# A change to a kernel

A Trainium2 kernel in Tile. Each change is traced through the code before it is run; then its result is given, and at the end why.

## The inputs

From the reference program:

~~~python
D_MODEL = 2048
BATCH = 1
SEQ = 256
DEPTH = 1
MLA_HEADS = 8
QK_NOPE = 128
QK_ROPE = 64
V_HEAD = 128
Q_LORA = 512
KV_LORA = 512
ROPE_THETA = 10000.0
Q_BLOCK = 128
GDN_HEADS = 8
GDN_DK = 128
GDN_DV = 128
CONV_WIDTH = 4
CHUNK = 64
GDN_QK = GDN_HEADS * GDN_DK
GDN_V = GDN_HEADS * GDN_DV
CONV_CH = 2 * GDN_QK + GDN_V
D_FF = ((8 * D_MODEL // 3 + 255) // 256) * 256
EPS = 1e-6
IN_SIZES = (Q_LORA, KV_LORA, QK_ROPE, GDN_QK, GDN_QK, GDN_V, GDN_V, GDN_HEADS, GDN_HEADS, 2 * D_MODEL)
IN_WIDTH = Q_LORA + KV_LORA + QK_ROPE + 2 * GDN_QK + 2 * GDN_V + 2 * GDN_HEADS + 2 * D_MODEL
GRID_W = 64
MIX_WIDTH = D_MODEL
CONV_WIDTH_2 = MIX_WIDTH // 2
NA_HEADS = 16
NA_HEAD_DIM = (MIX_WIDTH - CONV_WIDTH_2) // NA_HEADS
NA_WIDTH = NA_HEADS * NA_HEAD_DIM
CONV_KERNEL = 31
WIN_ROWS_MAX = 8
WIN_COLS = 16
D_FF_2 = 4 * D_MODEL
IN_COLS = 2 * CONV_WIDTH_2 + 3 * NA_WIDTH
RMS_EPS = 1e-6
LN_EPS = 1e-5
NEG_INF = -1e30
_drawn_inputs = setup_inputs
def setup_inputs(seed=0):
    out = dict(first_inputs(seed))
    for name, value in second_inputs(seed + 1).items():
        if name != "x":
            out[name + "_2"] = value
    return out
def setup_inputs(seed=0):
    import zlib
    import numpy as np
    out = dict(_drawn_inputs(seed))
    spreads = {}
    factors = {'b_ada': 4.874,
     'norm_mix': 8.0,
     'norm_ffn': 8.0,
     'q_a_norm': 8.0,
     'kv_a_norm': 8.0,
     'gdn_norm': 8.0,
     'b_dw_2': 4.215,
     'conv_ln_b_2': 7.949,
     'rpb_2': 8.0}
    for name, (base, spread) in spreads.items():
        noise = np.random.default_rng([zlib.crc32(name.encode()), seed]).standard_normal(out[name].shape)
        drawn = base * np.exp(spread * noise) if base else spread * noise
        out[name] = jnp.asarray(drawn.astype(out[name].dtype))
    for name, factor in factors.items():
        out[name] = (out[name] * factor).astype(out[name].dtype)
    return out
~~~

## The kernel

This version passes the check below. Parts that the changes do not touch are left out, as marked.

~~~python
from contextlib import ExitStack
import numpy as np
import concourse.bass as bass
import concourse.tile as tile
from concourse import mybir
F32 = mybir.dt.float32
F32R = mybir.dt.float32r
I32 = mybir.dt.int32
AF = mybir.ActivationFunctionType
ALU = mybir.AluOpType
AX = mybir.AxisListType
P = 128
T = 256
D = 2048
KT = D // P
NH = 8
UNIT = 1024
NS = 2
KGROUPS = ((0,), (1,), (2, 3), (4, 5), (6, 7), (8, 9), (10, 11), (12, 13), (14, 15))
NC = 12
HGROUPS = (range(0, 16), range(16, 32), range(32, 44))
EPS = 1e-6
NEG = -1e30
_VEC = {}
_off = 0
for _n, _w in (("c", 16), ("norm_mix", 16), ("norm_ffn", 16), ("b_ada", 96), ("final_norm", 16),
               ("pre_mix", 16), ("post_mix", 16), ("pre_mlp", 16), ("post_mlp", 16), ("q_a", 4),
               ("kv_a", 4), ("conv_w", 96), ("gdn_norm", 1), ("w_dw", 248), ("b_dw", 8),
               ("ln_g", 8), ("ln_b", 8), ("invf", 1), ("dt", 8), ("alog", 8), ("sel", 1)):
    _VEC[_n] = (_off, _w)
    _off += _w
NVEC = _off
RATE0 = 1.3
NGO = (16, 16, 16, 24)
RATES = (0.7, 0.7, 0.62, 1.8, 0.75, 3.5, 4.2, 2.3)
AHEAD = 2
CONSTS = ("ident", "tri", "rot", "causal")
MASKS = ("id", "lv0t", "lv0", "lv1", "lv2", "lv3", "lv4", "lv5")
def _const_array():
    i = np.arange(P)
    s, c = i[:, None], i[None, :]
    out = {"ident": s == c, "tri": s <= c}
    rot = np.zeros((P, P), np.float32)
    for b in range(0, P, 64):
        for r in range(32):
            rot[b + 32 + r, b + r] = -1.0
            rot[b + r, b + 32 + r] = 1.0
    out["rot"] = rot
    out["causal"] = np.where(c <= s, 0.0, NEG)
    for lv in range(6):
        b = 1 << lv
        out[f"lv{lv}"] = ((s // (2 * b)) == (c // (2 * b))) & ((s // b) % 2 == 0) & ((c // b) % 2 == 1)
    out["lv0t"], out["id"] = out["lv0"].T, out["ident"]
    half = lambda m: np.concatenate([m[:64, :64], m[64:, 64:]], axis=0)
    return np.concatenate([np.asarray(out[n], np.float32) for n in CONSTS]
                          + [np.asarray(half(out[n]), np.float32) for n in MASKS], axis=1)
def _blocks(w, order, width=P, UNIT=UNIT):
    k, n = w.shape
    t = w.reshape(k // P, P, n // width, width)
    ks = np.array([o[0] for o in order])
    cs = np.array([o[1] for o in order])
    per = UNIT // width
    assert len(order) % per == 0
    t = t[ks, :, cs, :].reshape(len(order) // per, per, P, width)
    return np.ascontiguousarray(t.transpose(0, 2, 1, 3)).reshape(len(order) // per, P, UNIT)
def _cols(v):
    return np.ascontiguousarray(v.reshape(-1, P).T)
def layout(I):
    I = {k: np.asarray(v) for k, v in I.items()}
    A = {}
    A["x"] = np.ascontiguousarray(I["x"][0].T.reshape(KT // 2, 2, P, T).transpose(0, 2, 1, 3)).reshape(KT // 2, P, 2 * T)
    A["pos"] = np.ascontiguousarray(np.broadcast_to(I["positions"][0][None, :], (P, T)))
    invf = (np.float32(1.0) / np.power(np.float32(10000.0), np.arange(0, 64, 2, dtype=np.float32) / np.float32(64.0)))
    sel = np.zeros((P, 1), np.float32)
    sel[::32] = 1.0
    vec = {
        "c": _cols(I["c"][0]), "norm_mix": _cols(I["norm_mix"][0]), "norm_ffn": _cols(I["norm_ffn"][0]),
        "b_ada": _cols(I["b_ada"][0]), "final_norm": _cols(I["final_norm"]),
        "pre_mix": _cols(I["pre_mix_g_2"][0]), "post_mix": _cols(I["post_mix_g_2"][0]),
        "pre_mlp": _cols(I["pre_mlp_g_2"][0]), "post_mlp": _cols(I["post_mlp_g_2"][0]),
        "q_a": _cols(I["q_a_norm"][0]), "kv_a": _cols(I["kv_a_norm"][0]),
        "conv_w": I["conv_w"][0].reshape(4, 24, P).transpose(2, 1, 0).reshape(P, 96),
        "gdn_norm": I["gdn_norm"][0].reshape(P, 1),
        "w_dw": I["w_dw_2"][0].reshape(31, 8, P).transpose(2, 1, 0).reshape(P, 248),
        "b_dw": _cols(I["b_dw_2"][0]), "ln_g": _cols(I["conv_ln_g_2"][0]), "ln_b": _cols(I["conv_ln_b_2"][0]),
        "invf": np.tile(invf, 4)[:, None], "dt": np.broadcast_to(I["dt_bias"][0], (P, 8)),
        "alog": np.broadcast_to(I["A_log"][0], (P, 8)), "sel": sel,
    }
    A["vec"] = np.ascontiguousarray(np.concatenate([vec[n] for n in _VEC], axis=1), dtype=np.float32)
    A["const"] = _const_array()
    wa = I["w_ada"][0]
    scsh = lambda o, n: [wa[:, D + o:D + o + n], wa[:, o:o + n]]
    A["adas"] = _blocks(np.concatenate(sum([scsh(P * q, P) for q in range(NS)], []), 1), [(k, q) for q in range(NS) for k in range(KT)], 256)
    pairs = sum([scsh(256 * q, 256) for q in range(NS // 2, 8)], [])
    A["ada0"] = _blocks(np.concatenate(pairs, 1), [(k, q) for q in range(8 - NS // 2) for k in range(KT)], 512, 512)
    A["adaf"] = _blocks(wa[:, 3 * D:4 * D], [(k, q) for q in range(4) for k in range(KT)], 512)
    A["ada1"] = _blocks(np.concatenate([wa[:, 2 * D:3 * D], wa[:, 4 * D:]], 1), [(k, q) for q in range(12) for k in range(KT)], 512)
    wi = I["w_in"][0]
    first = np.concatenate([wi[:, :1024], wi[:, 4160:5184], wi[:, 5200:]], 1)
    A["wk"] = _blocks(first, [(k, c) for g in KGROUPS for c in range(NC) for k in g], 512)
    parts = [wi[:, 1024:1088], wi[:, 5184:5200], np.zeros((D, 48), np.float32)]
    for h in range(NH):
        for b in (1088, 2112, 3136):
            parts.append(wi[:, b + 128 * h:b + 128 * h + 128])
    A["wq"] = _blocks(np.concatenate(parts, 1), [(k, c) for c in range(25) for k in range(KT)])
    uq = I["w_uq"][0].reshape(512, 8, 192)
    parts = []
    for h in range(0, 8, 2):
        parts += [uq[:, h, 128:], uq[:, h + 1, 128:], uq[:, h, :128], uq[:, h + 1, :128]]
    A["wuq"] = _blocks(np.concatenate(parts, 1), [(k, c) for c in range(12) for k in range(4)])
    ukv = I["w_ukv"][0].reshape(512, 8, 2, 128)
    A["wuk"] = _blocks(ukv[:, :, 0].reshape(512, 1024), [(k, c) for c in range(8) for k in range(4)])
    A["wuv"] = _blocks(ukv[:, :, 1].reshape(512, 1024), [(k, c) for c in range(2) for k in range(4)], 512)
    A["woab"] = _blocks(np.concatenate([I["w_o_mla"][0], I["w_o_gdn"][0]], 0),
                        [(k + 8 * u, c) for u in range(2) for c in range(4) for k in range(8)], 512)
    A["wo"] = _blocks(I["w_o"][0], [(k, c) for k in range(16) for c in range(4)] + [(k, c) for c in range(4, 16) for k in range(16)])
    wgu = I["w_gate_up"][0]
    A["wgu"] = _blocks(wgu, [(k, c + 44 * u) for k in range(KT) for c in range(2) for u in range(2)]
                       + [(k, c + 44 * u) for c in range(2, 44) for u in range(2) for k in range(KT)])
    A["wdn"] = _blocks(I["w_down"][0], [(k, c) for g in HGROUPS for c in range(16) for k in g])
    w2 = I["w_in_2"][0]
    A["wag"] = _blocks(w2[:, :2048], [(k, c + 8 * u) for c in range(8) for u in (1, 0) for k in range(KT)])
# ... lines 123 to 132 left out
    dc = np.clip(w[None] - w[:, None], -15, 15) + 15
    bias = np.where(inside, I["rpb_2"][0][:, dr, dc], np.float32(NEG)).astype(np.float32)
    A["bias"] = np.ascontiguousarray(bias.reshape(16, 2, P, T).transpose(0, 2, 1, 3)).reshape(16, P, 2 * T)
    return A
def emit(nc, tc, st, a):
    V, S, G, PE = nc.vector, nc.scalar, nc.gpsimd, nc.tensor
    sb = st.enter_context(tc.tile_pool(name="sb", bufs=1))
    pp = st.enter_context(tc.tile_pool(name="pp", bufs=1, space=bass.MemoryType.PSUM))
    dr = st.enter_context(tc.tile_pool(name="dr", bufs=1, space=bass.MemoryType.DRAM))
    NB = {"raw": 6, "hi": 3, "lo": 3, "H": 16, "G": 16, "Y": 16, "Z": 2, "zt": 4, "up": 2, "th": 2, "s2": 6, "qk": 2,
          "yi": 2, "kk": 2, "k1": 7, "ca": 2, "tx": 4, "vb": 1, "og": 1, "sa": 2, "ada": 1}
    AS = {"acc": "k1", "rb": "k1", "wT": "k1", "S": "k1", "qe": "k1"}
    cnt = [0]
    def tl(tag, shape=(P, T), dt=F32, bufs=None):
        cnt[0] += 1
        slot = AS.get(tag, tag)
        return sb.tile(list(shape), dt, tag=slot, name=f"{tag}{cnt[0]}", bufs=bufs or NB[slot])
    spare = {}
    def half(tag):
        if tag in spare:
            return spare.pop(tag)
        t = tl(tag, (P, 2 * T))
        spare[tag] = t[:, T:]
        return t[:, :T]
    def sm(n, dt=F32):
        return tl("sm", (P, n), dt, bufs=24)
    PB = {"ps": 4, "ax": 3, "O": 1}
    def ps(tag, n=T):
        cnt[0] += 1
        return pp.tile([P, n], F32, tag=tag, name=f"{tag}{cnt[0]}", bufs=PB[tag])
    def one(name, shape, dt=F32):
        return sb.tile(list(shape), dt, tag=name, name=name, bufs=1)
    vec = one("vec", (P, NVEC))
    S.dma_start(vec, a["vec"])
    const = one("const", (P, P * len(CONSTS) + 64 * len(MASKS)))
    cn = {n: const[:, P * i:P * i + P] for i, n in enumerate(CONSTS)}
    for i, n in enumerate(MASKS):
        cn[n] = const[:, P * len(CONSTS) + 64 * i:P * len(CONSTS) + 64 * i + 64]
    ident = cn["ident"]
    def vc(name, i=0, n=1):
        return vec[:, _VEC[name][0] + i:_VEC[name][0] + i + n]
    ones = one("ones", (P, P))
    G.memset(ones, 1.0)
    filler, credit, rate = [], [0.0], [0.0]
    def pump():
        credit[0] += rate[0]
        while credit[0] >= 1.0:
            credit[0] -= 1.0
            if not step():
                credit[0] = 0.0
    def step():
        while filler:
            try:
                next(filler[0])
                return True
            except StopIteration:
                filler.pop(0)
        return False
    def drain():
        while step():
            pass
    def merge(*gens):
        live = [[0.0, i, gen] for i, gen in enumerate(gens)]
        while live:
            e = min(live, key=lambda e: e[:2])
            try:
                e[0] += next(e[2])
            except StopIteration:
                live.remove(e)
    class Stream:
        def __init__(self, name, width=P, tag="raw"):
            self.src, self.w, self.i, self.u, self.ready, self.tag = a[name], width, UNIT, 0, [], tag
            self.size = a[name].shape[-1]
        def unit(self):
            raw = tl(self.tag, (P, self.size))
            nc.sync.dma_start(raw, self.src[self.u])
            self.u += 1
            return raw
        def ahead(self, n=1):
            for _ in range(n):
                raw = self.unit()
                hi, lo = tl("hi", (P, UNIT), F32R), tl("lo", (P, UNIT), F32R)
                nh = 1
                for i in range(nh):
                    sl = slice(UNIT * i // nh, UNIT * (i + 1) // nh)
                    S.activation(hi[:, sl], raw[:, sl], AF.Copy)
                    V.tensor_tensor(lo[:, sl], raw[:, sl], hi[:, sl].bitcast(F32), op=ALU.subtract)
                self.ready.append((hi, lo))
        def next(self):
            if self.i == UNIT:
                if not self.ready:
                    self.ahead()
                self.hi, self.lo = self.ready.pop(0)
                self.i = 0
                pump()
            sl = slice(self.i, self.i + self.w)
            self.i += self.w
            return self.hi[:, sl], self.lo[:, sl]
    HI, LO = slice(0, T), slice(T, 2 * T)
    def mm(out, stream, x, first, last):
        wh, wl = stream.next()
        PE.matmul(out, wh, x[:, HI], start=first, stop=False)
        PE.matmul(out, wh, x[:, LO], start=False, stop=False)
        PE.matmul(out, wl, x[:, HI], start=False, stop=last)
    turn = {}
    def mm2(out, stream, x, first, last):
        wh, wl = stream.next()
        name = id(out.tensor)
        turn[name] = wide = first or not turn[name]
        if wide:
            PE.matmul(out, wh, x, start=first, stop=False)
        PE.matmul(out[:, LO], wl, x[:, HI], start=False, stop=last and wide)
        if not wide:
            PE.matmul(out, wh, x, start=False, stop=last)
    def proj(out, stream, xs, mm=mm):
        for i, x in enumerate(xs):
            mm(out, stream, x, i == 0, i == len(xs) - 1)
    def proj_g(out, stream, xs, mm=mm):
        for i, x in enumerate(xs):
            mm(out, stream, x, i == 0, i == len(xs) - 1)
            yield 0.35
    def proj_tok_g(outs, stream, xs):
        n = len(xs)
        for i, x in enumerate(xs):
            wh, wl = stream.next()
            for j, out in enumerate(outs):
                h = slice(P * j, P * j + P)
                l = slice(T + P * j, T + P * j + P)
                PE.matmul(out, x[:, h], wh, start=(i == 0), stop=False)
                PE.matmul(out, x[:, h], wl, start=False, stop=False)
                PE.matmul(out, x[:, l], wh, start=False, stop=(i == n - 1))
            yield 1.36
    def proj_tok(outs, stream, xs):
        for _ in proj_tok_g(outs, stream, xs):
            pass
    def split(tag, src, scale=None):
        t = tl(tag, (P, 2 * T), F32R)
        if scale is None:
            S.activation(t[:, HI], src, AF.Copy)
            V.tensor_tensor(t[:, LO], src, t[:, HI].bitcast(F32), op=ALU.subtract)
        else:
            S.activation(t[:, HI], src, AF.Copy, scale=scale)
            V.scalar_tensor_tensor(t[:, LO], src, scale, t[:, HI].bitcast(F32), op0=ALU.mult, op1=ALU.subtract)
        return t
    def newton(src, n, mul, eps):
        v = sm(n)
        if isinstance(eps, float):
            V.tensor_scalar(v, src, mul, eps, op0=ALU.mult, op1=ALU.add)
        else:
            V.scalar_tensor_tensor(v, src, mul, eps, op0=ALU.mult, op1=ALU.add)
        return rsqrt(v, n)
# ... lines 284 to 286 left out
        V.tensor_scalar(i1, v.bitcast(I32), 1, None, op0=ALU.logical_shift_right)
        V.tensor_scalar(y.bitcast(I32), i1, -1, 0x5F1FFFF9, op0=ALU.mult, op1=ALU.add)
        c = 0.703952253
        V.tensor_tensor(t, y, y, op=ALU.mult)
        V.scalar_tensor_tensor(t, t, -c, v, op0=ALU.mult, op1=ALU.mult)
        V.scalar_tensor_tensor(y, t, c * 2.38924456, y, op0=ALU.add, op1=ALU.mult)
        V.tensor_tensor(t, y, y, op=ALU.mult)
        V.tensor_tensor(t, t, v, op=ALU.mult)
        V.tensor_scalar(w, t, 0.375, -1.25, op0=ALU.mult, op1=ALU.add)
        V.tensor_tensor(w, w, t, op=ALU.mult)
        V.scalar_tensor_tensor(y, w, 1.875, y, op0=ALU.add, op1=ALU.mult)
        return y
    class SumSq:
        def __init__(self):
            self.terms = []
        def add(self, src, scale=1.0):
            if len(self.terms) == 2:
                G.tensor_tensor(self.terms[0], self.terms[0], self.terms[1], op=ALU.add)
                self.terms.pop()
            q = tl("th" if self.terms else "acc")
            S.activation(q, src, AF.Square, scale=scale)
            self.terms.append(q)
    def tok_sums(sums):
        p = ps("ax")
        for i, s in enumerate(sums):
            terms = s.terms if isinstance(s, SumSq) else s
            for j in range(2):
                for n, t in enumerate(terms):
                    PE.matmul(p[:, 2 * i + j:2 * i + j + 1], t[:, P * j:P * j + P], ones[:, 0:1],
                              start=(n == 0), stop=(n == len(terms) - 1))
        return p[:, :2 * len(sums)]
    def bcast(out, r):
        for j in range(2):
            PE.transpose(out[:, P * j:P * j + P], r[:, j:j + 1].to_broadcast([P, P]), ident)
    def bcast_ps(r):
        p = ps("ax")
        bcast(p, r)
        return p
    def bcast_sb(r):
        p = ps("ax")
        bcast(p, r)
        t = tl("rb")
        S.activation(t, p, AF.Copy)
        return t
    mv = one("mv", (P, 96))
    cact = one("cact", (P, 16))
    def ada_pe(stream, chunks):
        n = P * len(chunks)
        p = ps("O", n)
        for k in range(0, KT, 4):
# ... lines 337 to 342 left out
            for g in range(4):
                o = n * g % stream.size
                PE.matmul(p[32 * g:32 * g + 32, :], cact[:, k + g:k + g + 1].to_broadcast([P, 32]),
                          w[n * g // stream.size][:, o:o + n], start=(k == 0), stop=(k == KT - 4), tile_position=(0, 32 * g))
        s = tl("ada", (P, n))
        S.activation(s, p, AF.Copy)
        ada_fin(s, chunks, vc("sel"))
        yield
    def ada_dve(stream, chunks):
# ... lines 352 to 363 left out
        yield
        ada_fin(s, chunks, ones[:, 0:1])
        yield
    def ada_fin(s, chunks, rhs):
        q = ps("ax")
        for i in range(len(chunks)):
            PE.matmul(q[:, i:i + 1], s[:, P * i:P * i + P], rhs, start=True, stop=True)
        n = len(chunks) // 2
        for i in (0, n):
            c = chunks[i]
            V.tensor_tensor(mv[:, c:c + n], q[:, i:i + n], vc("b_ada", c, n), op=ALU.add)
    tc_ = sm(16)
    S.activation(tc_, vc("c", 0, 16), AF.Tanh, scale=0.5)
    V.scalar_tensor_tensor(tc_, tc_, 1.0, vc("c", 0, 16), op0=ALU.add, op1=ALU.mult)
    V.tensor_scalar(cact, tc_, 0.5, None, op0=ALU.mult)
    x = []
    acc = None
    for k in range(KT // 2):
# ... lines 382 to 388 left out
        else:
            V.tensor_tensor(acc, acc, s, op=ALU.add)
    S.dma_start(ident, a["const"][:, :P])
    def modulate(src, rb, norm, sc, sh):
        g = sm(1)
        V.scalar_tensor_tensor(g, mv[:, sc:sc + 1], 1.0, norm, op0=ALU.add, op1=ALU.mult)
        t = tl("ca")
        V.scalar_tensor_tensor(t, src, g, rb, op0=ALU.mult, op1=ALU.mult)
        h = tl("H", (P, 2 * T), F32R)
        S.activation(h[:, HI], t, AF.Identity, bias=mv[:, sh:sh + 1])
        V.scalar_tensor_tensor(h[:, LO], t, mv[:, sh:sh + 1], h[:, HI].bitcast(F32), op0=ALU.add, op1=ALU.subtract)
        return h
    adas, ada0, wk = Stream("adas"), Stream("ada0", tag="Y"), Stream("wk", 512)
    h = []
    def ada_group(ks):
        if ks[0] < NS:
            for k in ks:
                yield from ada_pe(adas, [16 + k, k])
        else:
            for k in ks[::2]:
                yield from ada_pe(ada0, [16 + k, 17 + k, k, k + 1])
        for k in ks:
            h.append(modulate(x[k], rb, vc("norm_mix", k), 16 + k, k))
    start = ada_group(KGROUPS[0])
    rb = bcast_sb(newton(tok_sums([[acc[:, :T], acc[:, T:]]]), 2, 1.0 / D, EPS))
    filler.append(start)
    ltok = [[tl(n, (P, 512)) for n in c] for c in (("kk", "kk"), ("vb", "Z"))]
    ztok = [[tl("zt", (P, 512)) for _ in range(2)] for _ in range(2)]
    gtok = [[tl("G", (P, 512)) for _ in range(2)] for _ in range(8)]
    gkept = [[dr.tile([P, 512], F32, tag=f"g{c}{j}", name=f"gkept{c}{j}", bufs=1) for j in range(2)] for c in range(8)]
    accs = ltok + ztok + gtok
    lsq = sm(4)
    for gi, ks in enumerate(KGROUPS):
        drain()
        if gi + 1 < len(KGROUPS):
            nx = KGROUPS[gi + 1]
            filler.append(ada_group(nx))
            rate[0] = (4 * len(nx) if nx[0] < NS else 2 * len(nx)) / (6 * len(ks)) * RATE0
        for c in range(NC):
            if gi == 0 and c == 4:
                S.dma_start(const[:, P:], a["const"][:, P:])
            outs = [ps("ps", 512) for _ in range(2)]
            proj_tok(outs, wk, [h[k] for k in ks])
            for j in range(2):
                d = accs[c][j]
                if gi == 0:
                    S.activation(d, outs[j], AF.Copy)
                else:
                    V.tensor_tensor(d, outs[j], d, op=ALU.add)
                if gi < len(KGROUPS) - 1:
                    continue
                if c < 2:
                    t = tl("og", (P, 512))
                    S.activation(t, d, AF.Square, accum_out=lsq[:, 2 * c + j:2 * c + j + 1])
                elif c < 4:
                    t = tl("og", (P, 512))
                    S.activation(t, d, AF.Tanh, scale=0.5)
                    V.scalar_tensor_tensor(d, t, 1.0, d, op0=ALU.add, op1=ALU.mult)
                else:
                    S.activation(d, d, AF.Tanh, scale=0.5)
                    S.dma_start(gkept[c - 4][j], d)
    drain()
    ada1, adaf = Stream("ada1"), Stream("adaf")
    for q in range(4):
        filler.append(ada_dve(ada1, [32 + 4 * q + i for i in range(4)]))
    for q in range(4):
        filler.append(ada_dve(adaf, [48 + 4 * q + i for i in range(4)]))
    for q in range(4):
        filler.append(ada_dve(ada1, [64 + 4 * q + i for i in range(4)]))
    rate[0] = RATES[0]
    wq = Stream("wq")
    pm = ps("ps")
    proj(pm, wq, h)
    mz = tl("Z", (P, 512))
    misc = mz[:, :T]
    S.activation(misc, pm, AF.Copy)
    pt = ps("ax")
    for j in range(2):
        PE.transpose(pt[:, P * j:P * j + P], misc[:, P * j:P * j + P], ident)
    lg = one("lg", (P, 2, 16))
    V.tensor_copy(lg, pt.rearrange("p (j c) -> p j c", j=2)[:, :, 64:80])
    beta, g, ab, nb, ex, u, ln = [one(n, (P, 2, 8)) for n in ("beta", "g", "ab", "nb", "ex", "u", "ln")]
    S.activation(beta, lg[:, :, 0:8], AF.Tanh, scale=0.5)
    V.tensor_scalar(beta, beta, 0.5, 0.5, op0=ALU.mult, op1=ALU.add)
    V.tensor_tensor(g, lg[:, :, 8:16], vc("dt", 0, 8)[:, None, :].to_broadcast([P, 2, 8]), op=ALU.add)
    V.tensor_scalar(nb, g, -1.0, None, op0=ALU.mult)
    V.tensor_tensor(ab, g, nb, op=ALU.max)
    S.activation(ex, ab, AF.Exp, scale=-1.0)
    V.tensor_scalar(u, ex, 1.0, None, op0=ALU.add)
    S.activation(ln, u, AF.Ln)
    V.scalar_tensor_tensor(nb, u, -1.0, ex, op0=ALU.add, op1=ALU.subtract)
    V.reciprocal(ab, u)
    V.tensor_tensor(nb, nb, ab, op=ALU.mult)
    V.tensor_tensor(ln, ln, nb, op=ALU.subtract)
    V.scalar_tensor_tensor(g, g, 0.0, ln, op0=ALU.max, op1=ALU.add)
    ea = sm(8)
    S.activation(ea, vc("alog", 0, 8), AF.Exp)
    V.tensor_scalar(ea, ea, -1.0, None, op0=ALU.mult)
    V.tensor_tensor(g, g, ea[:, None, :].to_broadcast([P, 2, 8]), op=ALU.mult)
    pg = ps("ax")
    PE.matmul(pg[:, 0:16], cn["tri"], g.rearrange("p j c -> p (j c)"), start=True, stop=True)
    PE.matmul(pg[:, 16:32], ones, g.rearrange("p j c -> p (j c)"), start=True, stop=True)
    cum, kdf, bef = [one(n, (P, 2, 8)) for n in ("cum", "kdf", "bef")]
    f16 = lambda t: t.rearrange("p j c -> p (j c)")
    V.tensor_copy(f16(cum), pg[:, 0:16])
    V.tensor_tensor(f16(kdf), pg[:, 16:32], f16(cum), op=ALU.subtract)
    S.activation(kdf, kdf, AF.Exp)
    S.activation(bef, cum, AF.Exp)
    V.tensor_tensor(bef, bef, beta, op=ALU.mult)
    hb, ncum = one("hb", (P, 2, 8)), one("ncum", (P, 2, 8))
    V.tensor_scalar(ncum, cum, -1.0, None, op0=ALU.mult)
    V.tensor_scalar(hb, beta, 0.5, None, op0=ALU.mult)
    yb = []
    HALF = (slice(0, P), slice(P, T))
    R2 = (slice(0, 64), slice(64, P))
    AJ = [(i, j) for i in range(2) for j in range(2)]
    gn = one("gn", (P, 1))
    V.tensor_scalar(gn, vc("gdn_norm"), 0.5, None, op0=ALU.mult)
    def by_head(t, hp):
        return t[:, :, 2 * hp:2 * hp + 2].rearrange("p j a -> p a j")
    def conv4(c, out):
        p = ps("ps", 2 * T)
        yield from proj_g(p, wq, h, mm2)
        t = tl("th")
        S.activation(t, p[:, LO], AF.Copy)
        up = tl("up", (P, T + 32))
        G.memset(up[:, 0:3], 0.0)
        V.tensor_tensor(up[:, 3:3 + T], p[:, HI], t, op=ALU.add)
        y = tl("s2")
        S.activation(y, up[:, 3:3 + T], AF.Copy, scale=vc("conv_w", 4 * c + 3))
        for i in range(3):
            V.scalar_tensor_tensor(y, up[:, i:i + T], vc("conv_w", 4 * c + i), y, op0=ALU.mult, op1=ALU.add)
        t = tl("th")
        S.activation(t, y, AF.Tanh, scale=0.5)
        v3 = lambda q: q.rearrange("p (j c) -> p j c", j=2)
        V.scalar_tensor_tensor(out, v3(t), 1.0, v3(y), op0=ALU.add, op1=ALU.mult)
    W = one("wide", (P, 2, 2, P))
    G.memset(W, 0.0)
    W4 = W.rearrange("p a j c -> p (a j) c")
    held = {}
    def pair_in(hp):
        kq, v2 = tl("raw", (P, 2, 2, 2, P)), tl("G", (P, 2, 2, P))
        held[hp] = kq, v2
        for i in range(2):
            hd = 2 * hp + i
            yield from conv4(hd, kq[:, i, :, 1, :])
            yield from conv4(8 + hd, kq[:, i, :, 0, :])
            yield from conv4(16 + hd, v2[:, i])
    def pair_mid(hp):
        kq, v2 = held[hp]
        L, aT, qe = tl("G", (P, 2, 2, P)), tl("G", (P, 2, 2, P)), tl("qe", (P, 2, P))
        p = ps("ax", 512).rearrange("p (a j c) -> p a j c", a=2, j=2)
        for i, j in AJ:
            PE.transpose(p[:, i, j], cum[:, j, 2 * hp + i:2 * hp + i + 1].to_broadcast([P, P]), ident)
        S.activation(qe, p[:, :, 1], AF.Exp)
        for i, j in AJ:
            hd = 2 * hp + i
            S.activation(L[:, i, j], p[:, i, j], AF.Relu, bias=ncum[:, j, hd:hd + 1])
            S.activation(aT[:, i, j], p[:, i, j], AF.Relu, bias=cum[:, j, hd:hd + 1], scale=-1.0)
        S.activation(L, L, AF.Exp, scale=-1.0)
        S.activation(aT, aT, AF.Exp, scale=-1.0)
        f4 = lambda t: t.rearrange("p a j c -> p (a j) c")
        G.tensor_tensor(f4(aT), f4(aT), cn["tri"][:, None, :].to_broadcast([P, 4, P]), op=ALU.mult)
        G.tensor_tensor(qe, qe, kq[:, :, 1, 1, :], op=ALU.mult)
        yield 1.0
        ssk, ssq = sm(4), sm(4)
        junk = tl("og", (P, 512))
        pk = ps("ax", 512).rearrange("p (a j c) -> p a j c", a=2, j=2)
        for i, j in AJ:
            PE.transpose(pk[:, i, j], kq[:, i, j, 0, :], ident)
        for n, (i, j) in enumerate(AJ):
            S.activation(junk[:, P * n:P * n + P], pk[:, i, j], AF.Square, accum_out=ssk[:, n:n + 1])
        yield 1.0
        r4 = lambda t: t.rearrange("p (a j) -> p a j", a=2)
        ir, bk, kf = sm(4), sm(4), sm(4)
        V.tensor_scalar(ir, ssk, 4 * EPS, None, op0=ALU.add)
        V.reciprocal(ir, ir)
        V.tensor_tensor(r4(bk), by_head(beta, hp), r4(ir), op=ALU.mult)
        V.tensor_copy(r4(kf)[:, :, 0], by_head(kdf, hp)[:, :, 0])
        V.tensor_tensor(r4(kf)[:, :, 1], by_head(bef, hp)[:, :, 1], r4(ir)[:, :, 1], op=ALU.mult)
        kk = tl("kk", (P, 2, 2, P))
        V.tensor_tensor(f4(kk), f4(pk), kf[:, :, None].to_broadcast([P, 4, P]), op=ALU.mult)
        for i in range(2):
            p = ps("ax", 512).rearrange("p (j w c) -> p j w c", j=2, w=2)
            for j in range(2):
                PE.matmul(p[:, j].rearrange("p w c -> p (w c)"), kq[:, i, j, 0, :],
                          kq[:, i, j].rearrange("p w c -> p (w c)"), start=True, stop=True)
            for j in range(2):
                V.scalar_tensor_tensor(L[:, i, j], p[:, j, 0], bk[:, 2 * i + j:2 * i + j + 1], L[:, i, j], op0=ALU.mult, op1=ALU.mult)
            V.tensor_tensor(aT[:, i], p[:, :, 1], aT[:, i], op=ALU.mult)
            yield 1.0
        Q = [(i, j, b) for i, j in AJ for b in range(2)]
        c64 = lambda b: slice(64 * b, 64 * b + 64)
        def tx():
            t = tl("G", (P, 2, 4, 64))
            return t, t[:, 0].rearrange("p (a j) c -> p a j c", a=2), t[:, 1].rearrange("p (a j) c -> p a j c", a=2)
        def yi():
            t = tl("yi", (P, 4, 64))
            return t, t.rearrange("p (a j) c -> p a j c", a=2)
        p = ps("ax", 512).rearrange("p (a j c) -> p a j c", a=2, j=2)
        for i, j in AJ:
            PE.transpose(p[:, i, j], L[:, i, j], ident)
        TX, Tm, Xm = tx()
        m4 = lambda n, R: cn[n][R, None, :].to_broadcast([64, 4, 64])
        for b, R in enumerate(R2):
            V.tensor_tensor(TX[R, 0], f4(p)[R, :, c64(b)], m4("lv0", R), op=ALU.mult)
            G.tensor_tensor(TX[R, 1], f4(L)[R, :, c64(b)], m4("lv0t", R), op=ALU.mult)
        e8 = TX.rearrange("p w n c -> p (w n) c")
        V.tensor_tensor(e8, cn["id"][:, None, :].to_broadcast([P, 8, 64]), e8, op=ALU.subtract)
        yield 1.0
        for lv in range(1, 6):
            Y, Yv = yi()
            p = ps("ax", T).rearrange("p (a j c) -> p a j c", a=2, j=2)
            for i, j, b in Q:
                R = R2[b]
                PE.matmul(p[R, i, j], L[R, i, j, c64(b)], Tm[R, i, j], start=True, stop=True, tile_position=(64 * b, 64 * b))
            V.tensor_tensor(Y, f4(p), cn[f"lv{lv}"][:, None, :].to_broadcast([P, 4, 64]), op=ALU.mult)
            yield 1.2
            p = ps("ax", 512).rearrange("p (w n c) -> p w n c", w=2, n=4)
            for i, j, b in Q:
                R, n = R2[b], 2 * i + j
                PE.matmul(p[R, 0, n], Xm[R, i, j], Yv[R, i, j], start=True, stop=True, tile_position=(64 * b, 64 * b))
                if lv < 5 or b == 0:
                    PE.matmul(p[R, 1, n], Yv[R, i, j], Xm[R, i, j], start=True, stop=True, tile_position=(64 * b, 64 * b))
            if lv < 5:
                Tn, Tm, Xm = tx()
                V.tensor_tensor(Tn, TX, p, op=ALU.subtract)
                TX = Tn
            else:
                X1, X1v = yi()
                V.tensor_tensor(X1[R2[0]], TX[R2[0], 1], p[R2[0], 1], op=ALU.subtract)
                for b in (1, 0):
                    V.tensor_tensor(W4[R2[b], :, c64(b)], TX[R2[b], 0], p[R2[b], 0], op=ALU.subtract)
            yield 1.2
            if lv == 2:
                pv = ps("ax", 512).rearrange("p (n c) -> p n c", n=4)
                for n, (i, j) in enumerate(AJ):
                    PE.transpose(pv[:, n], v2[:, i, j], ident)
                r = newton(ssk, 4, 1.0, 4 * EPS)
                V.tensor_tensor(r4(r), r4(r), by_head(hb, hp), op=ALU.mult)
                vb = tl("vb", (P, 4, P))
                V.tensor_tensor(vb, pv, r[:, :, None].to_broadcast([P, 4, P]), op=ALU.mult)
                yield 1.0
            if lv == 3:
                pq = ps("ax", 512).rearrange("p (n c) -> p n c", n=4)
                for n, (i, j) in enumerate(AJ):
                    PE.transpose(pq[:, n], kq[:, i, j, 1, :], ident)
                junk = tl("og", (P, 512))
                for n in range(4):
                    S.activation(junk[:, P * n:P * n + P], pq[:, n], AF.Square, accum_out=ssq[:, n:n + 1])
                eq = tl("eq", (P, 4), bufs=2)
                V.tensor_scalar(eq, ssq, EPS * P, 4 * EPS * EPS * P, op0=ALU.mult, op1=ALU.add)
                yield 1.0
        p = ps("ax", T).rearrange("p (a j c) -> p a j c", a=2, j=2)
        A, B = R2
        for i, j in AJ:
            PE.matmul(p[A, i, j], L[B, i, j, A], W[B, i, j, B], start=True, stop=True, tile_position=(64, 0))
        Y, Yv = yi()
        S.activation(Y[A], p[A].rearrange("p a j c -> p (a j) c"), AF.Copy)
        yield 1.0
        p = ps("ax", T).rearrange("p (a j c) -> p a j c", a=2, j=2)
        for i, j in AJ:
            PE.matmul(p[A, i, j], X1v[A, i, j], Yv[A, i, j], start=True, stop=True, tile_position=(0, 0))
        S.activation(W4[A, :, B], p[A].rearrange("p a j c -> p (a j) c"), AF.Copy, scale=-1.0)
        yield 1.0
        wT = tl("wT", (P, 2, P))
        p = ps("ax").rearrange("p (a c) -> p a c", a=2)
        for i in range(2):
            PE.matmul(p[:, i], kk[:, i, 1], W[:, i, 1], start=True, stop=True)
        S.activation(wT, p, AF.Copy, scale=-1.0)
        vn = tl("Y", (P, 2, 2, P))
        p = ps("ax", 512).rearrange("p (n c) -> p n c", n=4)
        for n, (i, j) in enumerate(AJ):
            PE.matmul(p[:, n], W[:, i, j], vb[:, n], start=True, stop=True)
        S.activation(f4(vn), p, AF.Copy)
        held[hp] = vn, wT, qe, kk, aT, eq
        yield 1.0
    def pair_out(hp):
        vn, wT, qe, kk, aT, eq = held.pop(hp)
        f4 = lambda t: t.rearrange("p a j c -> p (a j) c")
        p = ps("ax").rearrange("p (a c) -> p a c", a=2)
        for i in range(2):
            PE.matmul(p[:, i], kk[:, i, 0], vn[:, i, 0], start=True, stop=True)
        Sm = tl("S", (P, 2, P))
        V.tensor_copy(Sm, p)
        yield 1.0
        p = ps("ax").rearrange("p (a c) -> p a c", a=2)
        for i in range(2):
            PE.matmul(p[:, i], wT[:, i], Sm[:, i], start=True, stop=True)
        V.tensor_tensor(vn[:, :, 1], p, vn[:, :, 1], op=ALU.add)
        yield 1.0
        O = ps("O", 512).rearrange("p (a j c) -> p a j c", a=2, j=2)
        for i in range(2):
            PE.matmul(O[:, i, 0], aT[:, i, 0], vn[:, i, 0], start=True, stop=True)
            PE.matmul(O[:, i, 1], aT[:, i, 1], vn[:, i, 1], start=True, stop=False)
            PE.matmul(O[:, i, 1], qe[:, i], Sm[:, i], start=False, stop=True)
        yield 1.0
        so = sm(4)
        og = tl("og", (P, 2, 2, P))
        for n, (i, j) in enumerate(AJ):
            S.activation(og[:, i, j], O[:, i, j], AF.Square, accum_out=so[:, n:n + 1])
        r = newton(so, 4, 1.0 / P, eq)
        yield 2.0
        for n, (i, j) in enumerate(AJ):
            hd = 2 * hp + i
            z = ztok[hd // 4][j][:, P * (hd % 4):P * (hd % 4) + P]
            V.scalar_tensor_tensor(og[:, i, j], O[:, i, j], r[:, n:n + 1], z, op0=ALU.mult, op1=ALU.mult)
        yield 1.0
        p = ps("ax", 512)
        for n, (i, j) in enumerate(AJ):
            PE.transpose(p[:, P * n:P * n + P], og[:, i, j], ident)
        for i in range(2):
            yb.append(split("Y", p[:, T * i:T * i + T], gn))
        yield 1.0
    lat = []
    def latents():
        r = newton(lsq, 4, 1.0 / 512, EPS)
        for c, nm in enumerate(("q_a", "kv_a")):
            for j in range(2):
                V.tensor_scalar(ltok[c][j], ltok[c][j], r[:, 2 * c + j:2 * c + j + 1], None, op0=ALU.mult)
            xs = []
            for i in range(4):
                p = ps("ax")
                for j in range(2):
                    PE.transpose(p[:, HALF[j]], ltok[c][j][:, P * i:P * i + P], ident)
                xs.append(split("Y", p, vc(nm, i)))
                yield 1.0
            lat.append(xs)
    cs = tl("Z", (P, 512))
    cos, sin = cs[:, :T], cs[:, T:]
    def rotary_tables():
        pos = tl("ca", dt=I32)
        S.dma_start(pos, a["pos"])
        ang, nr = tl("ca"), tl("ca")
        V.tensor_copy(ang, pos)
# ... lines 724 to 734 left out
        PI = 3.1415925
# ... lines 736 to 738 left out
        V.tensor_tensor(nr, ang, nr, op=ALU.max)
# ... lines 740 to 742 left out
    def rope(dst, src, n):
        p = ps("ax")
        PE.matmul(p[:n], cn["rot"][:n, :n], src, start=True, stop=True)
        t = tl("th")
        V.tensor_tensor(t[:n], p[:n], sin[:n], op=ALU.mult)
        G.tensor_tensor(dst, src, cos[:n], op=ALU.mult)
        G.tensor_tensor(dst, dst, t[:n], op=ALU.add)
    kpe = mz[:, T:]
    def shared_key():
        rope(kpe[0:64], misc[0:64], 64)
        V.tensor_copy(kpe[64:128], kpe[0:64])
        yield 1.0
    wuv, wuq, wuk = Stream("wuv", 512), Stream("wuq"), Stream("wuk")
    vt = [None, None]
    def values():
        vt[:] = [[half("Y") for _ in range(4)] for _ in range(2)]
        for c in range(2):
            outs = [ps("ps", 512) for _ in range(2)]
            yield from proj_tok_g(outs, wuv, lat[1])
            for j in range(2):
                for i in range(2):
                    S.activation(vt[j][2 * c + i], outs[j][:, T * i:T * i + T], AF.Copy)
            yield 1.0
    ya = []
    sc = 192.0 ** -0.5
    def attend(hd, qn, qp, kn, r0):
        R = slice(r0, r0 + 64)
        pT = [tl("tx"), tl("tx")]
        for qt in range(2):
            n = P * (qt + 1)
            qs = HALF[qt]
            p = ps("ax")
            PE.matmul(p[:, :n], qn[:, qs], kn[:, :n], start=True, stop=False)
            PE.matmul(p[:, :n], qp[R, qs], kpe[R, :n], start=False, stop=True, tile_position=(r0, 0))
            s = tl("sa")
            m, z = sm(1), sm(1)
            V.tensor_tensor_reduce(s[:, :n], p[:, :n], mask[:, P - P * qt:], 1.0, -3e38, op0=ALU.add, op1=ALU.max, accum_out=m)
            V.tensor_scalar(m, m, -sc, None, op0=ALU.mult)
            yield 2.0
            S.activation(s[:, :n], s[:, :n], AF.Exp, bias=m, scale=sc, accum_out=z)
            V.reciprocal(z, z)
            S.activation(s[:, :n], s[:, :n], AF.Copy, scale=z)
            yield 1.0
            pt = ps("ax")
            for j in range(qt + 1):
                PE.transpose(pt[:, HALF[j]], s[:, HALF[j]], ident)
            for j in range(qt + 1):
                S.activation(pT[j][:, qs], pt[:, HALF[j]], AF.Copy)
            yield 1.0
        o = ps("ax")
        e = HALF[hd % 2]
        PE.matmul(o[:, :P], vt[0][hd // 2][:, e], pT[0][:, :P], start=True, stop=True)
        PE.matmul(o[:, P:], vt[0][hd // 2][:, e], pT[0][:, P:], start=True, stop=False)
        PE.matmul(o[:, P:], vt[1][hd // 2][:, e], pT[1][:, P:], start=False, stop=True)
        ya.append(split("G", o))
    def queries(hp, out):
        p = ps("ps")
# ... lines 800 to 804 left out
            p = ps("ps")
# ... lines 806 to 808 left out
            p = ps("ps")
# ... lines 810 to 813 left out
    def chain(*gens):
        for gen in gens:
            yield from gen
    wab, wo = Stream("woab", 512), Stream("wo")
    def gate_tiles(c, u):
        out = []
        for j in range(2):
            t = tl("H", (P, 512))
            nc.sync.dma_start(t, gkept[c + 4 * u][j])
            out.append(t)
        return out
    mixt = []
    def mla_out():
        for c in range(4):
            g = gate_tiles(c, 0)
            outs = [ps("ps", 512) for _ in range(2)]
            yield from proj_tok_g(outs, wab, ya)
            for j in range(2):
                V.scalar_tensor_tensor(g[j], g[j], 1.0, outs[j], op0=ALU.add, op1=ALU.mult)
            mixt.append(g)
# ... lines 834 to 836 left out
    G.memset(mask[:, :P], 0.0)
    S.activation(mask[:, P:], cn["causal"], AF.Copy)
    merge(pair_mid(0), pair_in(1), *[attend(*t) for t in todo[0]], queries(1, todo[1]))
    merge(pair_mid(1), pair_out(0), pair_in(2), *[attend(*t) for t in todo[1]], queries(2, todo[2]))
# ... lines 841 to 846 left out
    for c in range(4):
        nx = gate_tiles(c + 1, 1) if c < 3 else None
        outs = [ps("ps", 512) for _ in range(2)]
# ... lines 850 to 853 left out
        for i in range(4):
            p = ps("ax")
            for j in range(2):
                PE.transpose(p[:, HALF[j]], g[j][:, P * i:P * i + P], ident)
            mix.append(split("G", p, 0.5))
        g = nx
# ... lines 860 to 867 left out
    first = [ps("ps", 2 * T) for _ in range(4)]
# ... lines 869 to 875 left out
            p = ps("ps", 2 * T)
# ... lines 877 to 885 left out
    h, first = [], [ps("ps", 2 * T) for _ in range(4)]
# ... lines 887 to 897 left out
    for gi, ks in enumerate(HGROUPS):
        hid = []
        for c in ks:
            if c < 2:
                pg, pu = first[2 * c:2 * c + 2]
            else:
                pg, pu = ps("ps", 2 * T), ps("ps", 2 * T)
                proj(pg, wgu, h, mm2)
                proj(pu, wgu, h, mm2)
            g, u, t = tl("tx"), tl("tx"), tl("th")
            S.activation(g, pg[:, LO], AF.Copy)
            V.tensor_tensor(g, pg[:, HI], g, op=ALU.add)
            S.activation(t, g, AF.Tanh, scale=0.5)
            S.activation(u, pu[:, LO], AF.Copy)
            V.tensor_tensor(u, pu[:, HI], u, op=ALU.add)
# ... lines 913 to 916 left out
        for m in range(16):
            p = ps("ps", 2 * T)
# ... lines 919 to 921 left out
            if gi == 2:
                ss[0].add(x[m])
                ss[1].add(x[m], scale=vc("final_norm", m))
                h2.append(split("H", x[m], fg[:, m:m + 1]))
    pss = tok_sums(ss)
# ... lines 927 to 933 left out
    rq = tl("rb")
    S.activation(rq, rb2, AF.Copy, scale=0.125)
    r12 = one("r12", (P, 4))
    V.tensor_copy(r12[:, 0:2], r2)
# ... lines 938 to 940 left out
    def conv31(i, up, y):
        S.activation(y, up[:, 0:T], AF.Copy, scale=vc("w_dw", 31 * i))
        for k in range(1, 31):
            yield
            V.scalar_tensor_tensor(y, up[:, k:k + T], vc("w_dw", 31 * i + k), y, op0=ALU.mult, op1=ALU.add)
        S.activation(y, y, AF.Identity, bias=vc("b_dw", i), scale=0.5)
        if i == 1:
            sumc.append(tl("acc"))
            G.tensor_tensor(sumc[0], cv[0], y, op=ALU.add)
        elif i:
            G.tensor_tensor(sumc[0], sumc[0], y, op=ALU.add)
        yield
    sumc, yc = [], []
    def layer_norm():
        pmean = ps("ax")
        PE.matmul(pmean, ones, sumc[0], start=True, stop=True)
        ss = SumSq()
        for i in range(8):
# ... lines 959 to 964 left out
        for i in range(8):
# ... lines 966 to 968 left out
            t = tl("th")
            S.activation(t, cv[i], AF.Tanh, scale=0.5)
            V.scalar_tensor_tensor(cv[i], t, 1.0, cv[i], op0=ALU.add, op1=ALU.mult)
            yc.append(split("G", cv[i], 0.5))
            yield
    rate[0] = RATES[3]
    for i in range(8):
        pg, pa = ps("ps"), ps("ps")
        proj(pg, wag, h2)
        proj(pa, wag, h2)
        if i == 7:
            wv2.ahead(2)
        t, s = tl("th"), tl("ca")
        V.tensor_tensor(s, pg, rb2, op=ALU.mult)
        S.activation(t, s, AF.Tanh, scale=0.5)
        s = tl("ca")
        V.tensor_tensor(s, pa, rb2, op=ALU.mult)
# ... lines 986 to 995 left out
    for c in range(2):
        outs = [ps("ps", 512) for _ in range(2)]
# ... lines 998 to 1000 left out
        for j in range(2):
            for i in range(2):
                S.activation(vn2[j][2 * c + i], outs[j][:, T * i:T * i + T], AF.Copy, scale=r12[:, j:j + 1])
    rate[0] = RATES[6]
    def na_in(hp, out):
        for tag, r in (("qk", rq), ("ca", rb2)):
            p = ps("ps")
            yield from proj_g(p, wqk, h2)
            t = tl(tag)
            V.tensor_tensor(t, p, r, op=ALU.mult)
            out.append(t)
    def na_head(hd, qf, kf, o):
        i = hd % 2
        R = slice(64 * i, 64 * i + 64)
        bi = tl("Z", (P, 512))
        S.dma_start(bi, a["bias"][hd])
        pT = [tl("tx"), tl("tx")]
        for qt in range(2):
            qs = slice(P * qt, P * qt + P)
            p = ps("ax")
            PE.matmul(p, qf[R, qs], kf[R, :], start=True, stop=True, tile_position=(64 * i, 0))
            s = tl("s2")
            m, z = sm(1), sm(1)
            V.tensor_tensor_reduce(s, p, bi[:, T * qt:T * qt + T], 1.0, -3e38, op0=ALU.add, op1=ALU.max, accum_out=m)
            V.tensor_scalar(m, m, -1.0, None, op0=ALU.mult)
            yield 1.7
            S.activation(s, s, AF.Exp, bias=m, accum_out=z)
            V.reciprocal(z, z)
            S.activation(s, s, AF.Copy, scale=z)
            yield 1.5
            pt = ps("ax")
            for j in range(2):
                PE.transpose(pt[:, P * j:P * j + P], s[:, P * j:P * j + P], ident)
            for j in range(2):
                S.activation(pT[j][:, qs], pt[:, P * j:P * j + P], AF.Copy)
            yield 1.0
        e = slice((64 * hd) % 256, (64 * hd) % 256 + 64)
        for j in range(2):
            PE.matmul(o[R, :], vn2[j][hd // 4][:, e], pT[j], start=(j == 0), stop=(j == 1), tile_position=(0, 64 * i))
        yield 1.0
    yy = []
# ... lines 1042 to 1055 left out
        p = ps("ps")
# ... lines 1057 to 1066 left out
        p = ps("ps")
        proj(p, wo2, yc)
        V.tensor_tensor(mx[m], p, mx[m], op=ALU.add)
# ... lines 1070 to 1074 left out
    first = [ps("ps", 2 * T) for _ in range(4)]
# ... lines 1076 to 1086 left out
    V.scalar_tensor_tensor(e4, v4, EPS, v4, op0=ALU.mult, op1=ALU.mult)
    f, ft, ss = [], [], SumSq()
    v3w = lambda t: t.rearrange("p (j c) -> p j c", j=2)
    for gi in range(4):
        hid = []
# ... lines 1092 to 1095 left out
                p = ps("ps", 2 * T)
# ... lines 1097 to 1102 left out
        for m in range(16):
            p = ps("ps", 2 * T)
# ... lines 1105 to 1117 left out
            if gi == 3:
                ss.add(f[m])
                S.activation(f[m], f[m], AF.Copy, scale=vc("post_mlp", m))
    rb = bcast_ps(newton(tok_sums([ss]), 2, 1.0 / D, e4))
    for i in range(8):
# ... lines 1123 to 1125 left out
def kernel(**inputs):
# ... lines 1127 to 1130 left out
    a = {n: nc.dram_tensor(n, v.shape, mybir.dt.from_np(v.dtype), kind="ExternalInput").ap() for n, v in arrays.items()}
    a["out"] = nc.dram_tensor("out", (KT // 2, P, 2 * T), F32, kind="ExternalOutput").ap()
# ... lines 1133 to 1139 left out
~~~

## The check

Each version is built for the chip and then run in the instruction-level simulator with its race detector on. The run must end, and the outputs must be finite and agree with the reference within bounds. A version can fail by a data race, a semaphore race, a deadlock, NaN or inf, wrong values, a read of memory that it has not written, or a refusal by the build. The simulator fills memory that was never written with NaN and refuses most reads of bytes that still belong to an earlier tile. Tile gives a tile its slot at its first write; tiles of one tag take their slots in the order in which the code first writes them, while other ready work may be reordered; a deadlock over slots is found when the kernel is built. The race detector takes semaphore waits and drains, with what follows from them, as order. Queue order serves between TensorE's matmuls and transposes, except in the row-tile case below; on another engine it does not order a compute instruction's write after an earlier compute instruction's read, whatever the distance. It also counts as data races, when nothing orders them, two engines on one PSUM bank and 32-partition quadrant, reads included; two matmuls from different row tiles of one tiling mode into one bank and quadrant; and two Pool instructions in which different Q7 cores both read or both write the same 16 partitions, the cores being counted from each operand's start partition. A wait on an engine's compute instruction covers its earlier compute instructions. Most reads of SBUF or PSUM bytes last written under another tensor's name are refused, padding included.

## Change 1, to the kernel above

~~~diff
--- before.py
+++ after.py
@@ -34,12 +34,13 @@
 NGO = (16, 16, 16, 24)
 RATES = (0.7, 0.7, 0.62, 1.8, 0.75, 3.5, 4.2, 2.3)
 AHEAD = 2
-CONSTS = ("ident", "tri", "rot", "causal")
+CONSTS = ("ident", "tri", "trib", "rot", "causal")
 MASKS = ("id", "lv0t", "lv0", "lv1", "lv2", "lv3", "lv4", "lv5")
 def _const_array():
     i = np.arange(P)
     s, c = i[:, None], i[None, :]
-    out = {"ident": s == c, "tri": s <= c}
+    same = (s // 64) == (c // 64)
+    out = {"ident": s == c, "tri": s <= c, "trib": same & (s <= c)}
     rot = np.zeros((P, P), np.float32)
     for b in range(0, P, 64):
         for r in range(32):
@@ -486,14 +487,24 @@
     V.tensor_scalar(ea, ea, -1.0, None, op0=ALU.mult)
     V.tensor_tensor(g, g, ea[:, None, :].to_broadcast([P, 2, 8]), op=ALU.mult)
     pg = ps("ax")
-    PE.matmul(pg[:, 0:16], cn["tri"], g.rearrange("p j c -> p (j c)"), start=True, stop=True)
-    PE.matmul(pg[:, 16:32], ones, g.rearrange("p j c -> p (j c)"), start=True, stop=True)
+    f16 = lambda t: t.rearrange("p j c -> p (j c)")
+    LOW, HIGH = slice(0, 64), slice(64, P)
+    PE.matmul(pg[:, 0:16], cn["trib"], f16(g), start=True, stop=True)
+    PE.matmul(pg[:, 16:32], ones[LOW], f16(g)[LOW], start=True, stop=True)
+    PE.matmul(pg[:, 32:48], ones[HIGH], f16(g)[HIGH], start=True, stop=True, tile_position=(64, 0))
     cum, kdf, bef = [one(n, (P, 2, 8)) for n in ("cum", "kdf", "bef")]
-    f16 = lambda t: t.rearrange("p j c -> p (j c)")
+    tot0, cumt, nfull = ex, u, ab
     V.tensor_copy(f16(cum), pg[:, 0:16])
-    V.tensor_tensor(f16(kdf), pg[:, 16:32], f16(cum), op=ALU.subtract)
+    V.tensor_copy(f16(tot0), pg[:, 16:32])
+    V.tensor_tensor(f16(kdf), pg[:, 32:48], f16(cum), op=ALU.subtract)
+    V.tensor_tensor(kdf[LOW], tot0[LOW], kdf[LOW], op=ALU.add)
+    V.tensor_tensor(cumt[LOW], cum[LOW], tot0[LOW], op=ALU.subtract)
+    V.tensor_copy(cumt[HIGH], cum[HIGH])
+    V.tensor_copy(bef[LOW], cum[LOW])
+    V.tensor_tensor(bef[HIGH], cum[HIGH], tot0[HIGH], op=ALU.add)
+    V.tensor_scalar(nfull, bef, -1.0, None, op0=ALU.mult)
     S.activation(kdf, kdf, AF.Exp)
-    S.activation(bef, cum, AF.Exp)
+    S.activation(bef, bef, AF.Exp)
     V.tensor_tensor(bef, bef, beta, op=ALU.mult)
     hb, ncum = one("hb", (P, 2, 8)), one("ncum", (P, 2, 8))
     V.tensor_scalar(ncum, cum, -1.0, None, op0=ALU.mult)
@@ -540,11 +551,15 @@
         p = ps("ax", 512).rearrange("p (a j c) -> p a j c", a=2, j=2)
         for i, j in AJ:
             PE.transpose(p[:, i, j], cum[:, j, 2 * hp + i:2 * hp + i + 1].to_broadcast([P, P]), ident)
-        S.activation(qe, p[:, :, 1], AF.Exp)
+        A, B = R2
+        S.activation(qe[:, :, A], p[:, :, 1, A], AF.Exp)
         for i, j in AJ:
             hd = 2 * hp + i
-            S.activation(L[:, i, j], p[:, i, j], AF.Relu, bias=ncum[:, j, hd:hd + 1])
-            S.activation(aT[:, i, j], p[:, i, j], AF.Relu, bias=cum[:, j, hd:hd + 1], scale=-1.0)
+            if j:
+                S.activation(qe[:, i, B], p[:, i, 1, B], AF.Exp, bias=tot0[:, 1, hd:hd + 1])
+            for C, bl, bt in ((A, nfull, cum), (B, ncum, cumt)):
+                S.activation(L[:, i, j, C], p[:, i, j, C], AF.Relu, bias=bl[:, j, hd:hd + 1])
+                S.activation(aT[:, i, j, C], p[:, i, j, C], AF.Relu, bias=bt[:, j, hd:hd + 1], scale=-1.0)
         S.activation(L, L, AF.Exp, scale=-1.0)
         S.activation(aT, aT, AF.Exp, scale=-1.0)
         f4 = lambda t: t.rearrange("p a j c -> p (a j) c")
@@ -640,7 +655,6 @@
                 V.tensor_scalar(eq, ssq, EPS * P, 4 * EPS * EPS * P, op0=ALU.mult, op1=ALU.add)
                 yield 1.0
         p = ps("ax", T).rearrange("p (a j c) -> p a j c", a=2, j=2)
-        A, B = R2
         for i, j in AJ:
             PE.matmul(p[A, i, j], L[B, i, j, A], W[B, i, j, B], start=True, stop=True, tile_position=(64, 0))
         Y, Yv = yi()
~~~

### Trace

1. The diff, hunk by hunk.
- Hunk 1: `CONSTS` gains "trib", a triangle cut into 64×64 diagonal blocks. The `const` tile grows by 128 fp32 columns, and the offsets of "rot", "causal" and the masks shift.
- Hunk 2: the two gate matmuls into `pg` (PSUM tag "ax") become three: `trib` with K=128, `ones[LOW]` with K=64 at rows 0 to 63, and `ones[HIGH]` with K=64 at `tile_position=(64, 0)`. `ex`, `u`, `ab` are reused as `tot0`, `cumt`, `nfull`. Vector instructions on partition halves are added, and `bef` is exponentiated in place.
- Hunk 3: in `pair_mid`, `A, B = R2` moves up. `qe`, `L` and `aT` are written by column halves with new bias pointers.
- Hunk 4: the later `A, B = R2` is removed.

2. Constants. Do host and device agree on the new layout? `_const_array` concatenates `out[n] for n in CONSTS` and then the masks. `emit` sizes `const` as `P * len(CONSTS) + 64 * len(MASKS)` = 640 + 512 = 1152 columns, and slices `cn` from the same tuples. "ident" stays at columns 0 to 127, loaded by `S.dma_start(ident, a["const"][:, :P])`. `S.dma_start(const[:, P:], a["const"][:, P:])` at `gi == 0 and c == 4` covers "trib" at columns 256 to 383, traced long before its first read. Both sides match.

3. SBUF growth is 128 × 4 = 512 bytes per partition. No new tile is created, since `tot0, cumt, nfull = ex, u, ab`. The full total cannot be formed from the printed lines, so a refusal for space is neither shown nor excluded.

4. The three matmuls. `pg = ps("ax")` is one tile `[P, 256]` fp32, 1 KiB per partition, inside a single bank.
- M1: lhsT `cn["trib"]` [128,128], rhs [128,16], output columns 0 to 15, full array.
- M2: lhsT `ones[LOW]` [64,128], rhs `f16(g)[LOW]` [64,16], output `pg[:, 16:32]` on all 128 partitions. Row tile at 0, 64 rows.
- M3: lhsT `ones[HIGH]` [64,128], rhs `f16(g)[HIGH]` starting at partition 64, output `pg[:, 32:48]` on all 128 partitions. Row tile at 64.

Legality: the Trainium skill, "TensorE: Matmul & The Clock Gate", requires the tile position to match the operands' start partitions. M3 has operands at 64 and output at 0, which matches (64, 0). M2's operands and output start at 0. Each matmul has `start=True, stop=True`, so clearing written-bits leaves the other columns' data readable.

5. Do M2 and M3 collide? Both are 64-row by 128-column tiles, one tiling mode, at different row tiles (0 and 64). Both have M = 128, so both write quadrants 0 to 3 of the bank that holds `pg`. Disjoint columns do not separate them: the Trainium skill, "PSUM — Partial Sum Buffer", states that two TensorE writes from different row tiles of one tiling mode into one bank and quadrant raise the collision error at four or more fp32 columns, and these write 16 each. The check counts this pair as a data race and excludes row tiles from queue order.

What could order them? They are adjacent in the code and read only `ones` and `g`. M3 has no data dependence on M2: columns 16:32 against 32:48. Any wait for `g` is a wait on the Vector engine and is already met for M1. Tile gives two TensorE instructions on one bank queue order only. If the scheduler places other ready matmuls between them, such as `ada_fin` or head projections, a wait from those could order the pair only when it follows from M2's completion. The first reader of M2's output is `V.tensor_copy(f16(tot0), pg[:, 16:32])`, and the readers of that bank are traced after M3 and are serialized behind it. No printed line closes the pair, and the race stands.

6. How do the existing row-tiled matmuls differ? In the `lv` loop, `tile_position=(64 * b, 64 * b)` writes `p[R, ...]` with `R = R2[b]`: b = 0 goes to quadrants 0 and 1, b = 1 to quadrants 2 and 3, so no quadrant is shared. The `(64, 0)` matmuls into `p[A, i, j]` are a single row tile in their own `ps("ax", T)`. M2 with M3 is the new case of two row tiles over the same quadrants.

7. Vector instructions after the matmuls. `pg[:, 16:32]` and `pg[:, 32:48]` are written on all 128 partitions, each holding the half sums T0 and T1. Each instruction has at most one PSUM input. The two-SBUF-input ones pair `tot0[LOW]` with `kdf[LOW]`, `cum[LOW]` with `tot0[LOW]`, and `cum[HIGH]` with `tot0[HIGH]`: equal start partitions, legal. The reused tiles keep their own names "ex", "u", "ab". Their last reads are `scalar_tensor_tensor(nb, u, -1.0, ex, ...)`, `S.activation(ln, u, AF.Ln)`, `V.reciprocal(ab, u)` and `tensor_tensor(nb, nb, ab, ...)`, all tile accesses that Tile tracks before the overwrite. `bef` is written on LOW and HIGH before `nfull` reads it whole, and `cumt` likewise is complete before `pair_mid`.

8. Values of the gates. Let c be the block cumsum and F the old full cumsum: F = c on LOW, c + T0 on HIGH.
- `kdf` HIGH: T1 − c = (T0 + T1) − F. LOW: T0 + T1 − c. Both equal the old total minus F.
- `bef` before Exp is F. `nfull` = −F is read before the in-place Exp, in trace order on a tracked tile.
- `ncum` = −c, `cumt` = c − T0 on LOW and c on HIGH.

9. `pair_mid`, with partition s and column t, where `p[s, t]` = c[t].
- `qe`: columns A give exp(c[t]) = exp(F[t]). Columns B, for (i, j) = (0,1) and (1,1), give exp(c[t] + T0), with `tot0[:, 1, hd]` equal on every partition. Both heads and both halves are written.
- `L`, columns A: c[t] − F[s] = F[t] − F[s]. Columns B, s HIGH: c[t] − c[s], exact. Columns B, s LOW: differs from before, but relu then exp(−x) stays in (0, 1]. That block is unused: the reads are the diagonal blocks `c64(b)` on `R2[b]` and `L[B, i, j, A]`, and the transpose is read only on diagonal blocks.
- `aT`, columns A, s LOW: c[s] − c[t], exact. s HIGH is zeroed by `cn["tri"]` and finite. Columns B, s LOW: c[s] − T0 − c[t] = F[s] − F[t]. s HIGH: exact.

The arithmetic is preserved. All readers of this `p` are on the Scalar engine, so no second reader shares the bank.

10. Hunk 4. `A, B` are locals of `pair_mid`, now bound earlier. The new loop binds `C, bl, bt`, and the `lv` loop uses `b` and `R`, so `A` and `B` still hold `R2` at the later uses. No wait goes with the removed line.

11. Weighing. Constants, operands, initialisation and values hold. A space refusal from 512 more bytes is possible but unsupported by the printed lines. The unordered pair M2 and M3, from row tiles 0 and 64 into the bank of `pg` on all four quadrants, is met at the gate computation before `pair_mid`. The forecast is a data race reported as a PSUM bank conflict between these two matmuls.

Verdict before the run: it fails with a data race (chance of passing: 8 in 100).

### Result

The version failed with a data race.

~~~text
PsumBankConflict: PSUM bank conflict (core 0): PE WRITE(ax770_3073) and the earlier PE WRITE(ax770_3073) both use PSUM bank 0, partitions 0-31, and nothing orders them: the earlier instruction is PE instruction #1411 and engine PE is only synchronized with PE instructions through #1389. PSUM collision: two Tensor Engine matmuls from different row tiles (stationary operands at SBUF partitions 0 and 64, tiling mode 64x128) write the same PSUM bank quadrant (partitions 0-127 and 0-127) without ordering. The PE array runs different row tiles of one tiling mode concurrently; on trn2 this is NRT error 1004 (PSUM_COLLISION) at 4 or more fp32 columns per matmul and silently wrong sums at 1-2 columns.
Prior Instruction I-3075 :  PE Matmult out=[dt.float32@ax770_3073_set+16:[[256, 128], [1, 16]]] in=[dt.float32@g_3050_set:[[16, 64], [1, 16]], dt.float32@ones_66_set:[[128, 64], [1, 128]]] start_tensor_calc=True stop_tensor_calc=True tile_size=(64, 128) tile_position=(0, 0) 
Current Instruction I-3076 :  PE Matmult out=[dt.float32@ax770_3073_set+32:[[256, 128], [1, 16]]] in=[dt.float32@g_3050_set+1024:[[16, 64], [1, 16]], dt.float32@ones_66_set+8192:[[128, 64], [1, 128]]] start_tensor_calc=True stop_tensor_calc=True tile_size=(64, 128) tile_position=(64, 0)  update:S[PE_49]+=23
~~~

## Trying a fix

Step 5 found it: I-3075 is M2, at (0, 0) into ax770 columns 16 to 31; I-3076 is M3, at (64, 0) into columns 32 to 47. A separate "ax" tile for M3 supplies the missing bank separation and keeps both half sums.

~~~diff
--- before.py
+++ after.py
@@ -492,10 +492,11 @@
     PE.matmul(pg[:, 0:16], cn["trib"], f16(g), start=True, stop=True)
     PE.matmul(pg[:, 16:32], ones[LOW], f16(g)[LOW], start=True, stop=True)
-    PE.matmul(pg[:, 32:48], ones[HIGH], f16(g)[HIGH], start=True, stop=True, tile_position=(64, 0))
+    pgh = ps("ax")
+    PE.matmul(pgh[:, 0:16], ones[HIGH], f16(g)[HIGH], start=True, stop=True, tile_position=(64, 0))
     cum, kdf, bef = [one(n, (P, 2, 8)) for n in ("cum", "kdf", "bef")]
     tot0, cumt, nfull = ex, u, ab
     V.tensor_copy(f16(cum), pg[:, 0:16])
     V.tensor_copy(f16(tot0), pg[:, 16:32])
-    V.tensor_tensor(f16(kdf), pg[:, 32:48], f16(cum), op=ALU.subtract)
+    V.tensor_tensor(f16(kdf), pgh[:, 0:16], f16(cum), op=ALU.subtract)
     V.tensor_tensor(kdf[LOW], tot0[LOW], kdf[LOW], op=ALU.add)
     V.tensor_tensor(cumt[LOW], cum[LOW], tot0[LOW], op=ALU.subtract)
~~~

Two live "ax" tiles never share a bank, so M2 and M3 no longer meet. The tag has three slots and only two are needed here; both are released by the Vector reads that follow, so no slot deadlock is expected. PSUM and SBUF totals stay the same. The remaining risk is a later fault that the first one hid, in the half-column writes of `pair_mid`; steps 8 and 9 support those values. Chance of passing: 90 in 100.

The patched version passed the check.

The pass confirms that giving the `ones[HIGH]` matmul its own tile `pgh` removes the conflict and that no second fault lay behind it in the simulator; the patched version was not run on a chip. The patch cures the fault: the two row tiles write different banks, and both half sums stay. It gives up one more of the three "ax" slots until the subtraction into `kdf` has read `pgh`.

## Why change 1 failed

The deciding rule is in the Trainium skill, "PSUM — Partial Sum Buffer", and the check holds to it: two matmuls from different row tiles of one tiling mode must not write one bank and quadrant unordered, even in disjoint columns. Before the change both gate matmuls used all 128 rows, so queue order served. By the skill page a chip would be harmed too, with 16 columns per matmul (not run).

The trace in hindsight. Step 5 decided it, and the message names exactly its pair.

Step 3 left a space refusal open; the build accepted the 512 extra bytes. Step 5's doubt about other matmuls scheduled between the pair is settled too: nothing ordered them. The patched version keeps the code of steps 7 to 10 apart from the `pgh` read, and its outputs agree with the reference in the simulator, within the check's bounds. Step 2's host side rested partly on the left-out lines of `kernel`.

To carry over. When a change puts two matmuls in different row tiles of one tiling mode (here `tile_position=(64, 0)` beside a 64-row operand at partition 0), check whether both outputs fall in the same PSUM bank and quadrant. Disjoint columns and queue order do not separate them; a separate PSUM tile or disjoint quadrants do, and a wait that orders the second after the first also removes the conflict.
